# A change to a kernel

A Trainium2 kernel in raw Bass. Each change is traced through the code before it is run; then its result is given, and at the end why.

## The inputs

From the reference program:

~~~python
D_MODEL = 1024
BATCH = 1
SEQ = 1024
DEPTH = 1
DEC_BATCH = 8
DEC_SEQ = 1
PAST_LEN = 8192
PAGE_SIZE = 128
D_CONV = D_MODEL // 2
CONV_W = 31
D_GMLP = D_MODEL // 2
GMLP_HEADS = 8
GMLP_HEAD_DIM = D_GMLP // GMLP_HEADS
CHUNK = 128
IN_W = 2 * D_CONV + 2 * D_GMLP + 2 * D_MODEL
PEER_HEADS = 8
N_KEYS = 128
N_EXPERTS = N_KEYS * N_KEYS
D_KEY = 256
TOPK = 16
PEER_BLOCK = 128
EPS = 1e-6
kernel_name = "hybrid_conv_gmlp_peer_adaln_step"
_drawn_inputs = setup_inputs
def setup_inputs(seed: int = 0) -> dict:
    key = jax.random.key(seed)
    ks = jax.random.split(key, 32)
    def nrm(k, shape, scale):
        return scale * jax.random.normal(k, shape, jnp.float32)
    L = DEPTH
    return {
        "x_prompt": nrm(ks[0], (BATCH, SEQ, D_MODEL), 1.0),
        "x_sample": nrm(ks[1], (DEC_BATCH, DEC_SEQ, D_MODEL), 1.0),
        "state_conv": nrm(ks[2], (DEPTH, DEC_BATCH, CONV_W - 1, D_CONV), 0.5),
        "c_prompt": nrm(ks[3], (BATCH, D_MODEL), 1.0),
        "c_sample": nrm(ks[4], (DEC_BATCH, D_MODEL), 1.0),
        "w_ada": nrm(ks[5], (L, D_MODEL, 6 * D_MODEL), 0.5 * D_MODEL ** -0.5),
        "b_ada": nrm(ks[6], (L, 6 * D_MODEL), 0.02),
        "g_mix": 1.0 + nrm(ks[7], (L, D_MODEL), 0.05),
        "w_in": nrm(ks[8], (L, D_MODEL, IN_W), D_MODEL ** -0.5),
        "w_dw": nrm(ks[9], (L, CONV_W, D_CONV), CONV_W ** -0.5),
        "b_dw": nrm(ks[10], (L, D_CONV), 0.02),
        "g_cn": 1.0 + nrm(ks[11], (L, D_CONV), 0.05),
        "b_cn": nrm(ks[12], (L, D_CONV), 0.02),
        "w_conv_out": nrm(ks[13], (L, D_CONV, D_MODEL), D_CONV ** -0.5),
        "g_v": 1.0 + nrm(ks[14], (L, D_GMLP), 0.05),
        "b_v": nrm(ks[15], (L, D_GMLP), 0.02),
        "w_s": nrm(ks[16], (L, GMLP_HEADS, CHUNK, CHUNK), CHUNK ** -0.5),
        "b_s": 1.0 + nrm(ks[17], (L, GMLP_HEADS, CHUNK), 0.1),
        "w_gmlp_out": nrm(ks[18], (L, D_GMLP, D_MODEL), D_GMLP ** -0.5),
        "w_out": nrm(ks[19], (L, D_MODEL, D_MODEL), D_MODEL ** -0.5),
        "g_ffn": 1.0 + nrm(ks[20], (L, D_MODEL), 0.05),
        "w_q": nrm(ks[21], (L, D_MODEL, PEER_HEADS * D_KEY), D_MODEL ** -0.5),
        "k1": nrm(ks[22], (L, N_KEYS, D_KEY // 2), (D_KEY // 2) ** -0.5),
        "k2": nrm(ks[23], (L, N_KEYS, D_KEY // 2), (D_KEY // 2) ** -0.5),
        "u_tab": nrm(ks[24], (L, N_EXPERTS, D_MODEL), D_MODEL ** -0.5),
        "v_tab": nrm(ks[25], (L, N_EXPERTS, D_MODEL), (PEER_HEADS * TOPK) ** -0.5),
        "g_final": 1.0 + nrm(ks[26], (D_MODEL,), 0.05),
    }
def setup_inputs(seed=0):
    import zlib
    import numpy as np
    out = dict(_drawn_inputs(seed))
    spreads = {}
    factors = {'b_dw': 8.0,
     'g_cn': 8.0,
     'b_cn': 8.0,
     'b_v': 2.855,
     'b_s': 3.538,
     'g_ffn': 8.0,
     'w_q': 4.125,
     'k1': 4.097,
     'k2': 4.193,
     'u_tab': 4.589,
     'v_tab': 4.108}
    for name, (base, spread) in spreads.items():
        noise = np.random.default_rng([zlib.crc32(name.encode()), seed]).standard_normal(out[name].shape)
        drawn = base * np.exp(spread * noise) if base else spread * noise
        out[name] = __import__('jax').numpy.asarray(drawn.astype(out[name].dtype))
    for name, factor in factors.items():
        out[name] = (out[name] * factor).astype(out[name].dtype)
    return out
~~~

## The kernel

This version passes the check below. Parts that the changes do not touch are left out, as marked.

~~~python
from contextlib import ExitStack
import numpy as np
import concourse.bass as bass
from concourse import mybir
D = 1024
NP = 1024
NS = 8
NT = NP + NS
P = 128
KC = D // P
DC = 512
CC = DC // P
W = 31
NB = NP // P
NBT = NB + 1
H = 8
HD = 64
NCH = 2 * H
TOP = 16
NKEY = 128
EPS = 1e-6
ROWS = [16, 8, 5, 4, 3, 2, 2, 2] + [1] * 8
NC = sum(ROWS)
LOW = -3.0e38
NSLOT = H * TOP
RING = 3
PIECE = 2048
NB1 = 4
GW = 520
RB1, RB2 = 6, 8
TICKS = NB1 * NSLOT
HEAVY = 3
FRONT_TICKS = 500
ROUTE_PIECES = 10
ROUTE_EXP = [2 * (ROUTE_PIECES * i + 6) for i in range(NB1 - 1)]
class Group:
    pass
def gap(n):
    for _ in range(n):
        yield
def build(nc, t):
    f32, u32 = mybir.dt.float32, mybir.dt.uint32
    ALU, ACT, AX = mybir.AluOpType, mybir.ActivationFunctionType, mybir.AxisListType
    ctx = ExitStack()
    with ctx:
        def sb(name, shape, dt=f32):
            return ctx.enter_context(nc.sbuf_tensor(name, shape, dt))
        def part(area, at, *shape):
            names = "abc"[:len(shape)]
            spec = "p (%s) -> p %s" % (" ".join(names), " ".join(names))
            return area[:, at:at + int(np.prod(shape))].rearrange(spec, **dict(zip(names, shape)))
# ... lines 52 to 54 left out
        mod_rows = big[0:1 + NS, 0:6 * D]
# ... lines 56 to 60 left out
        AW = 512 + W - 1
# ... lines 62 to 92 left out
        eid = sb("eid", [P, NBT, NSLOT], u32)
        eid_s = sb("eid_s", [P, NSLOT])
# ... lines 95 to 102 left out
        cT = sb("cT", [P, KC, 1 + NS])
        sigc = sb("sigc", [P, KC, 1 + NS])
        bada = sb("bada", [P, 48])
        gmix = sb("gmix", [P, KC])
        gffn = sb("gffn", [P, KC])
        mod = sb("mod", [P, 48, 1 + NS])
        scale1 = sb("scale1", [P, KC, 1 + NS])
        scale2 = sb("scale2", [P, KC, 1 + NS])
# ... lines 111 to 127 left out
        ps = ctx.enter_context(nc.psum_tensor("ps", [P, 8, 512], f32))
        def bank2(b):
            return ps[:, b:b + 2, :].rearrange("p b n -> p (b n)")
        def pair(i):
            return 2 + 2 * (i % 3)
        group_names = """x_in sum_sq mean_sq root xs_ready xT_mm nT_done gate_mm lin_mm sig_a a_done
            u_mm u_done v_mm v_stat v_root v_done sg_mm sg_done conv gb_mm ob_mm sig_b mb_done mean_mm yc sq_act
            var_mm std_act yn_done sig_y y_done ga_mm oa_mm sig_g m_done wo_mm x1_done gt_mm gt_done t2b_mm n2_done
            q_mm q_done s_mm s_done sm_diff sm_exp routes tables out_x1""".split()
        S = {f"{n}{g}": ctx.enter_context(nc.semaphore(f"{n}{g}")) for n in group_names for g in (1, 2)}
        for n in """c_in small_in gfin_in consts masked sigmoid_c silu ada_mm ada_row adaT_mm mod_done
                dve_chain pool_chain dots gelu weights rows_used acc_done acc_read hist_kept x_again
                xb_mm s_dots s_gelu s_weights s_acc idx_ready idxs_ready qs_mm
                x1_back x2_done fin_sq fin_ms fin_root y_ready out_y out_hist out_v""".split():
            S[n] = ctx.enter_context(nc.semaphore(n))
        s_piece = [ctx.enter_context(nc.semaphore(f"piece{i}")) for i in range(RING)]
        s_row = [ctx.enter_context(nc.semaphore(f"rows{i}")) for i in range(RB2)]
        fills = [len(range(r, TICKS, RB1)) if r < RB1 else 0 for r in range(RB2)]
        def width(b):
            return P if b < NB else NS
# ... lines 148 to 164 left out
        def cols(b):
            i = b % 4 if b < NB else 4
            return slice(i * P, i * P + width(b))
        def local(b):
            return b if b < NB1 else b - NB1
        w_in, pieces, first_piece = t["w_in"], [], {}
        for i in range(24):
            pieces.append(("ada", t["w_ada"], i, S["ada_mm"], i + 1))
        for g in (G1, G2):
            ng = g.ng
            first_piece[g.n] = len(pieces)
            for half in range(2):
                pieces.append(("in", w_in, 2 + half, g.S["lin_mm"], 2 * ng * (half + 1)))
                pieces.append(("in", w_in, half, g.S["lin_mm"], 2 * ng * (half + 1)))
            for half in range(2):
                pieces.append(("in", w_in, 4 + half, g.S["u_mm"], 2 * ng * (half + 1)))
            for half in range(2):
                pieces.append(("in", w_in, 6 + half, g.S["v_mm"], g.nb))
            for base, wout, done in ((12, t["w_gmlp_out"], "ob_mm"), (8, t["w_conv_out"], "oa_mm")):
                for col in range(4):
                    if col % 2 == 0:
                        pieces.append(("out", wout, col // 2, g.S[done], 2 * ng * (col + 2)))
                    pieces.append(("in", w_in, base + col, g.S[done], 2 * ng * (col + 1)))
            for i in range(4):
                pieces.append(("wo", t["w_out"], i, g.S["wo_mm"], g.nb * (i + 1)))
            for i in range(8):
                pieces.append(("wq", t["w_q"], i, g.S["q_mm"], 2 * ng * (i + 1)))
        def piece(n):
            k = CC if pieces[n][0] == "out" else KC
            return wring[:, (n % RING) * PIECE:(n % RING + 1) * PIECE].rearrange("p (k n) -> p k n", k=k)
        def norm_steps(g):
            yield from [1] * (g.nb + 7)
            yield from [2] * (2 * g.nb)
# ... lines 198 to 212 left out
        def interleave(peer, front):
            weights = list(front_weights(G2))
            total, spent, at = sum(weights), 0, 0
            for tick in range(TICKS):
                peer(tick)
                while at < len(weights) and spent < total * (tick + 1) / FRONT_TICKS:
                    spent += weights[at]
                    at += 1
                    next(front, None)
            for _ in front:
                pass
        taps_per_step = {g.n: -(-CC * W // (2 * CC * g.ng + 4 * g.nb + 3 * KC * g.ng)) for g in (G1, G2)}
        def x1_again(b):
            return mbuf[:, b * D:(b + 1) * D] if b < NB1 else wring[:, (b - NB1) * D:(b - NB1 + 1) * D]
        gfin = wring[:, 5 * D:6 * D]
        SMALL_IN = 16 * (4 + CC + 2 * H + 2)
        block = ctx.enter_context(nc.Block())
        @block.sync
        def _(sp):
# ... lines 232 to 235 left out
            def load(n):
                kind, src, col, _, _ = pieces[n]
                if n >= RING:
                    done, count = pieces[n - RING][3:]
                    sp.wait_ge(done, count)
                w = 512 if kind == "out" else 256
                sp.dma_start(piece(n), src[:, col * w:(col + 1) * w].rearrange("(k p) n -> p k n", p=P)
                             ).then_inc(s_piece[n % RING], 16)
# ... lines 244 to 258 left out
            def spill(g):
                sp.wait_ge(g.S["x1_done"], 4 * g.nb)
                for b in g.blocks:
                    w = width(b)
                    sp.dma_start(t["x1_rows"][b * P:b * P + w, :], g.xn[0:w, local(b), :]).then_inc(g.S["out_x1"], 16)
# ... lines 264 to 298 left out
            for b in range(NBT):
                w = width(b)
                sp.dma_start(x1_again(b)[0:w, :], t["x1_rows"][b * P:b * P + w, :]).then_inc(S["x1_back"], 16)
            sp.dma_start(gfin, t["g_final"].broadcast_to([P, D])).then_inc(S["gfin_in"], 16)
        @block.tensor
        def _(pe):
            mmul = nc.tensor.matmul
            def arrived(n):
                pe.wait_ge(s_piece[n % RING], 16 * (n // RING + 1))
            def ada_turn(n):
                pe.wait_ge(S["ada_row"], n + 1)
                for j in range(2):
                    at = (2 * n + j) * (1 + NS)
                    mm = nc.tensor.transpose(ps[:, 2, at:at + 1 + NS], mod_rows[:, (2 * n + j) * P:(2 * n + j + 1) * P],
                                             ident[0:1 + NS, 0:1 + NS])
                mm.then_inc(S["adaT_mm"], 1)
            pe.wait_ge(S["silu"], 1)
            pe.wait_ge(S["consts"], 1)
            for n in range(24):
                arrived(n)
                if n >= 4:
                    pe.wait_ge(S["ada_row"], n - 3)
                for c in range(KC):
                    mm = mmul(ps[0:1 + NS, 4 + n % 4, 0:256], cT[:, c, :], piece(n)[:, c, :],
                              start=(c == 0), stop=(c == KC - 1))
                mm.then_inc(S["ada_mm"], 1)
                if n >= 1:
                    ada_turn(n - 1)
            ada_turn(23)
            pe.wait_ge(S["mod_done"], 1)
            def front(g):
                s, tg, ng, nb = g.S, g.tg, g.ng, g.nb
                n = first_piece[g.n]
                def tiles(n, col, gi, out, done, src=nT, k=KC):
                    for c in range(k):
                        mm = mmul(out, piece(n)[:, c, col:col + P], src[:, c, gi * tg:(gi + 1) * tg],
                                  start=(c == 0), stop=(c == k - 1))
                        if c == k - 1:
                            mm.then_inc(done, 1)
                        if c % 4 == 3:
                            yield
                def norm(turn):
                    yield from gap(nb + 7)
                    for i, b in enumerate(g.blocks):
                        w = width(b)
                        pe.wait_ge(s["xs_ready"], turn * nb + i + 1)
                        if i >= 3:
                            pe.wait_ge(s["nT_done"], turn * nb + i - 2)
                        for c in range(KC):
                            mm = nc.tensor.transpose(bank2(pair(i))[:, c * P:c * P + w], xs[0:w, i % 2, c * P:(c + 1) * P],
                                                     ident[0:w, 0:w])
                        mm.then_inc(s["xT_mm"], 1)
                        yield from gap(2)
# ... lines 352 to 384 left out
                                      piece(n + half)[:, c, :], start=(c == 0), stop=(c == KC - 1))
                            if (half, c) == (1, KC - 1):
                                mm.then_inc(s["v_mm"], 1)
                            if c % 4 == 3:
                                yield
                n += 2
                yield from gap(12)
                pe.wait_ge(s["v_done"], nb)
                pe.wait_ge(S["masked"], 1)
                for i, b in enumerate(g.blocks):
                    if i >= 3:
                        pe.wait_ge(s["sg_done"], i - 2)
                    for c in range(CC):
# ... lines 398 to 407 left out
                def branch(n, src, gate_sem, out_sem, done):
                    for i in range(KC * ng):
                        j, gi = i // ng, i % ng
                        if i % (4 * ng) == 0:
                            no = n
                            arrived(no)
                            n += 1
                        if i % (2 * ng) == 0:
                            arrived(n)
                        if i >= 3:
                            pe.wait_ge(s[done], i - 2)
                        yield from tiles(n, (j % 2) * P, gi, ps[:, pair(i), 0:tg], s[gate_sem])
                        yield from tiles(no, (j % 4) * P, gi, ps[:, pair(i) + 1, 0:tg], s[out_sem], src, CC)
                        if i % (2 * ng) == 2 * ng - 1:
                            n += 1
                    yield from gap(5)
                yield from branch(n, uT, "gb_mm", "ob_mm", "mb_done")
                n += 6
                pe.wait_ge(s["conv"], CC * W + (1 if g.n == 2 else 0))
                pe.wait_ge(s["mb_done"], KC * ng)
                for gi in range(ng):
                    for c in range(CC):
                        mm = mmul(ps[:, 2 + gi, 0:tg], onesm[:], yT[:, c, gi * tg:(gi + 1) * tg],
                                  start=(c == 0), stop=(c == CC - 1))
                    mm.then_inc(s["mean_mm"], 1)
                    yield
                yield from gap(6)
                pe.wait_ge(s["sq_act"], ng)
                for gi in range(ng):
                    for c in range(CC):
                        mm = mmul(ps[:, 4 + gi, 0:tg], onesm[:], ysq[:, c, gi * tg:(gi + 1) * tg],
                                  start=(c == 0), stop=(c == CC - 1))
                    mm.then_inc(s["var_mm"], 1)
                    yield
                yield from gap(6)
                yield from gap(5)
                pe.wait_ge(s["y_done"], CC)
                yield from branch(n, yT, "ga_mm", "oa_mm", "m_done")
                n += 6
                pe.wait_ge(s["m_done"], KC * ng)
                for k, bank in ((2, 2), (5, 4)) if g.n == 1 else ((2, None),):
                    for c in range(KC):
                        at = slice(c * P, (c + 1) * P)
                        mm = mmul(bank2(bank or 2)[:, at], mod[:, k * KC + c, 0:1].broadcast_to([P, P]), ident[:],
                                  start=True, stop=True)
                        if g.n == 2:
                            mm = nc.tensor.transpose(bank2(6)[0:NS, at], mod[:, k * KC + c, 1:1 + NS], ident[:])
# ... lines 455 to 521 left out
            def open_acc(b):
                if b >= 1:
                    pe.wait_ge(S["acc_read"], b)
                for half in range(2):
                    mmul(ps[:, half, :], zero[:], zero[:, 0:1].broadcast_to([P, 512]), start=True, stop=False)
            def close_acc():
                for half in range(2):
                    mm = mmul(ps[:, half, :], zero[:], zero[:, 0:1].broadcast_to([P, 512]), start=False, stop=True)
                mm.then_inc(S["acc_done"], 1)
            def value(j, r):
                for half in range(2):
                    mm = mmul(ps[:, half, :], diag[:, j, :], rows[:, r, D + 512 * half:D + 512 * (half + 1)],
                              start=False, stop=False)
                return mm
            def peer(tick):
                if tick == 0:
                    return
                n = tick - 1
                if n % NSLOT == 0:
                    open_acc(n // NSLOT)
                pe.wait_ge(S["weights"], n + 1)
                value(n % 4, n % RB1).then_inc(S["rows_used"], 1)
                if n % NSLOT == NSLOT - 1:
                    close_acc()
# ... lines 546 to 557 left out
            def sample_x(k):
                if k >= 3:
                    pe.wait_ge(S["s_dots"], k - 2)
                for half in range(2):
                    mm = mmul(ps[:, pair(k) + half, :], ident[0:NS, k:k + 1].broadcast_to([NS, P]),
                              xn2[0:NS, 4, 512 * half:512 * (half + 1)], start=True, stop=True)
                mm.then_inc(S["xb_mm"], 1)
# ... lines 565 to 574 left out
            mm.then_inc(S["s_acc"], 1)
        @block.scalar
        def _(act_):
            ac = nc.scalar.activation
            act_.wait_ge(S["c_in"], 64)
            ac(sigc[:], cT[:], ACT.Sigmoid).then_inc(S["sigmoid_c"], 1)
            for n in range(24):
                act_.wait_ge(S["ada_mm"], n + 1)
                ac(mod_rows[:, n * 256:(n + 1) * 256], ps[0:1 + NS, 4 + n % 4, 0:256], ACT.Copy).then_inc(S["ada_row"], 1)
            def front(g):
                s, tg, ng, nb = g.S, g.tg, g.ng, g.nb
                if g.n == 2:
                    yield from gap(2)
                def norm(turn):
                    for i, b in enumerate(g.blocks):
# ... lines 590 to 600 left out
                        if i == 4:
                            act_.wait_ge(s["sum_sq"], turn * nb + 1)
                        ac(out, x, ACT.Square, accum_out=stat[0:w, 0, b:b + 1]).then_inc(s["sum_sq"], 1)
                        yield
                    yield from gap(2)
                    act_.wait_ge(s["mean_sq"], turn + 1)
                    lo, hi = g.blocks[0], g.blocks[-1] + 1
                    ac(stat[:, 1, lo:hi], stat[:, 0, lo:hi], ACT.Sqrt).then_inc(s["root"], 1)
                    yield from gap(5 + 2 * nb)
                if g.n == 2:
                    act_.wait_ge(S["q_mm1"], NCH * G1.ng)
                    act_.wait_ge(S["t2b_mm1"], G1.nb)
                yield from norm(0)
                yield from gap(5)
                for i in range(CC * ng):
# ... lines 616 to 619 left out
                    elif i == 0:
                        act_.wait_ge(s["xT_mm"], nb)
                    ac(sig[:, i % 2, 0:tg], ps[:, pair(i), 0:tg], ACT.Sigmoid).then_inc(s["sig_a"], 1)
                    yield
                yield from gap(5)
                if g.n == 2:
                    act_.wait_ge(S["routes1"], G1.nb)
                for i in range(CC * ng):
                    c, gi = i // ng, i % ng
                    yield
                    act_.wait_ge(s["u_mm"], i + 1)
                    ac(uT[:, c, gi * tg:(gi + 1) * tg], ps[:, 2 + i % 6, 0:tg], ACT.Copy).then_inc(s["u_done"], 1)
                    yield
                yield from gap(5)
                for i in range(nb + 2):
                    yield
                    if i >= 2:
                        b = g.blocks[i - 2]
                        w = width(b)
                        act_.wait_ge(s["v_stat"], i - 1)
                        ac(vroot[0:w, b:b + 1], mv[0:w, b, 1:2], ACT.Sqrt, bias=eps[0:w, :]).then_inc(s["v_root"], 1)
                    yield from gap(3)
                yield from gap(4 + 2 * nb + 5)
                def gates(gate_sem, sig_sem, done):
                    for i in range(KC * ng):
                        yield from gap(2)
                        act_.wait_ge(s[gate_sem], i + 1)
                        if i >= 2:
                            act_.wait_ge(s[done], i - 1)
                        ac(sig[:, i % 2, 0:tg], ps[:, pair(i), 0:tg], ACT.Sigmoid).then_inc(s[sig_sem], 1)
                        yield
                    yield from gap(5)
                yield from gates("gb_mm", "sig_b", "mb_done")
                yield from gap(ng + 3)
                act_.wait_ge(s["yc"], 1)
                if g.n == 2:
                    act_.wait_ge(S["out_v"], 16)
                for gi in range(ng):
                    at = slice(gi * tg, (gi + 1) * tg)
                    ac(ysq[:, :, at], yT[:, :, at], ACT.Square).then_inc(s["sq_act"], 1)
                    yield
                yield from gap(3)
                act_.wait_ge(s["var_mm"], ng)
                for gi in range(ng):
                    ac(rbc[:, gi * tg:(gi + 1) * tg], ps[:, 4 + gi, 0:tg], ACT.Sqrt, bias=eps[:]).then_inc(s["std_act"], 1)
                yield from gap(4)
                act_.wait_ge(s["yn_done"], 1)
                for c in range(CC):
                    ac(ysq[:, c, 0:g.nt], yT[:, c, 0:g.nt], ACT.Sigmoid, scale=cvec[:, 1, c:c + 1],
                       bias=cvec[:, 2, c:c + 1]).then_inc(s["sig_y"], 1)
                yield from gap(7)
                act_.wait_ge(s["mb_done"], KC * ng)
                yield from gates("ga_mm", "sig_g", "m_done")
                act_.wait_ge(s["gt_mm"], 1)
                if g.n == 1:
                    act_.wait_ge(S["adaT_mm"], 24)
                    ac(gt2[:], bank2(4), ACT.Copy)
                else:
                    act_.wait_ge(s["v_done"], nb)
                    act_.wait_ge(s["sg_done"], nb)
                    ac(gts, bank2(6)[0:NS, :], ACT.Copy)
                ac(g.gt1, bank2(2), ACT.Copy).then_inc(s["gt_done"], 1)
                yield from gap(2)
                yield from gap(8 * nb + 3)
# ... lines 684 to 714 left out
            def numerators(g):
                for i, b in enumerate(g.blocks):
                    act_.wait_ge(g.S["sm_diff"], i + 1)
                    ac(gate[:, b, :], gate[:, b, :], ACT.Exp).then_inc(g.S["sm_exp"], 1)
                    yield
# ... lines 720 to 723 left out
            def peer(tick):
                j = tick % 4
                act_.wait_ge(S["dots"], tick + 1)
                ac(gel[:, j:j + 1], act[:, j:j + 1], ACT.Gelu).then_inc(S["gelu"], 1)
                if tick in ROUTE_EXP:
                    next(G1.numerators)
            interleave(peer, front(G2))
            for bb in range(NB - NB1):
                def gelu(q, at):
                    act_.wait_ge(S["dots"], at + 1)
                    ac(gel[:, 2 * q:2 * q + 2], act[:, 2 * q:2 * q + 2], ACT.Gelu).then_inc(S["gelu"], 1)
# ... lines 735 to 757 left out
        def _(pool):
# ... lines 759 to 765 left out
            gp.memset(eye8[:], 0.0).then_inc(S["pool_chain"], 1)
            pool.wait_ge(S["pool_chain"], 1)
            gp.affine_select(out=eye8[:], in_=eye8[:], compare_op=ALU.not_equal, fill=1.0, base=0,
                             pattern=[[1, NS], [-1, NS]], channel_multiplier=0)
            gp.affine_select(out=ident[:], in_=ident[:], compare_op=ALU.not_equal, fill=1.0, base=0,
                             pattern=[[-1, P]], channel_multiplier=1).then_inc(S["consts"], 1)
            pool.wait_ge(S["small_in"], SMALL_IN)
            gp.affine_select(out=wsT, in_=wsT, compare_op=ALU.is_ge, fill=0.0, base=0,
                             pattern=[[0, H], [1, P]], channel_multiplier=-1).then_inc(S["masked"], 1)
            def fetch(r, index, done):
                gp.indirect_dma_start(rows[:, r, :], None, t["experts"],
                                      bass.IndirectOffsetOnAxis(ap=index, axis=0)).then_inc(done, 16)
            for n in range(TICKS):
                b, slot = n // NSLOT, n % NSLOT
                if slot == 0:
                    pool.wait_ge(S["routes1"], b + 1)
                if n >= RB1:
                    pool.wait_ge(S["rows_used"], n - RB1 + 1)
                fetch(n % RB1, eid[:, b, slot:slot + 1], s_row[n % RB1])
            pool.wait_ge(S["rows_used"], TICKS)
            pool.wait_ge(S["q_mm2"], NCH * G2.ng)
            pool.wait_ge(S["routes2"], 1)
            slots = eid[:].rearrange("p b n -> p (b n)")
            gp.tensor_copy(idx[:, 0:2], slots[:, NB1 * NSLOT:NB1 * NSLOT + 2]).then_inc(S["idx_ready"], 1)
            for bb in range(NB - NB1):
                def eight(m, last=False):
                    for q in range(8):
                        if last and q == 7:
                            pool.wait_ge(S["routes2"], bb + 2)
                        pool.wait_ge(S["idx_ready"], m * 8 + (bb * 64 + q + 1))
                        pool.wait_ge(S["rows_used"], m * 8 + (TICKS - RB2 // 2 + bb * 64 + q + 1))
                        nxt, at = 2 * ((q + 1) % 8), m * 16 + ((NB1 + bb) * NSLOT + 2 * q + 2)
                        gp.tensor_copy(idx[:, nxt:nxt + 2], slots[:, bass.ds(at, 2)]).then_inc(S["idx_ready"], 1)
                        for k in range(2):
                            r = (2 * q + k) % RB2
                            fetch(r, idx[:, 2 * q + k:2 * q + k + 1], s_row[r])
# ... lines 802 to 810 left out
        def _(dve):
            v = nc.vector
            k_ = [0]
            def link(ins):
                k_[0] += 1
                ins.then_inc(S["dve_chain"], 1)
                dve.wait_ge(S["dve_chain"], k_[0])
            def rsqrt(lo, hi):
                sq_, root_, out, tmp = (stat[:, i, lo:hi] for i in range(4))
                link(v.reciprocal(out, root_))
                link(v.tensor_tensor(tmp, out, out, ALU.mult))
                link(v.tensor_tensor(tmp, tmp, sq_, ALU.mult))
                link(v.tensor_scalar(tmp, tmp, -0.5, 1.5, ALU.mult, ALU.add))
                link(v.tensor_tensor(out, out, tmp, ALU.mult))
            dve.wait_ge(S["sigmoid_c"], 1)
            v.tensor_tensor(cT[:], cT[:], sigc[:], ALU.mult).then_inc(S["silu"], 1)
            dve.wait_ge(S["adaT_mm"], 24)
            link(v.tensor_tensor(mod[:], ps[:, 2, 0:48 * (1 + NS)].rearrange("p (k n) -> p k n", k=48),
                                 bada[:].unsqueeze(2).broadcast_to([P, 48, 1 + NS]), ALU.add))
            for sc, gg, kk in ((scale1, gmix, 1), (scale2, gffn, 4)):
                last = v.scalar_tensor_tensor(out=sc[:], in0=mod[:, kk * KC:(kk + 1) * KC, :], scalar=1.0,
                                              in1=gg[:].unsqueeze(2).broadcast_to([P, KC, 1 + NS]),
                                              op0=ALU.add, op1=ALU.mult)
            last.then_inc(S["mod_done"], 1)
            dve.wait_ge(S["mod_done"], 1)
            def front(g):
                s, tg, ng, nb = g.S, g.tg, g.ng, g.nb
                lo, hi = g.blocks[0], g.blocks[-1] + 1
                if g.n == 2:
                    yield from gap(4)
                def norm(turn):
                    scale, shift = ((scale1, 0), (scale2, 3))[turn]
                    def scaled(i):
                        w = width(g.blocks[i])
                        if i >= 2:
                            dve.wait_ge(s["xT_mm"], turn * nb + i - 1)
                        x = g.xn if g.n == 1 or turn == 1 else x_first
                        v.tensor_scalar(xs[0:w, i % 2, :], x[0:w, i, :], stat[0:w, 2, lo + i:lo + i + 1], None, ALU.mult
                                        ).then_inc(s["xs_ready"], 1)
                    yield from gap(nb - 1)
                    dve.wait_ge(s["sum_sq"], (turn + 1) * nb)
                    v.tensor_scalar(stat[:, 0, lo:hi], stat[:, 0, lo:hi], 1.0 / D, EPS, ALU.mult, ALU.add
                                    ).then_inc(s["mean_sq"], 1)
                    yield from gap(3)
                    dve.wait_ge(s["root"], turn + 1)
                    rsqrt(lo, hi)
                    yield
                    scaled(0)
                    scaled(1)
                    yield from gap(4)
                    for i, b in enumerate(g.blocks):
                        dve.wait_ge(s["xT_mm"], turn * nb + i + 1)
                        src = bank2(pair(i))
                        if b < NB:
                            for c in range(KC):
                                last = v.tensor_scalar(nT[:, c, cols(b)], src[:, c * P:(c + 1) * P],
# ... lines 867 to 900 left out
                    v.tensor_copy(hist[:], aT[:, :, 512:512 + W - 1]).then_inc(S["hist_kept"], 1)
# ... lines 902 to 908 left out
                def conv(count):
                    for n in range(taps[0], min(taps[0] + count, CC * W)):
                        kk, c = n // CC, n % CC
                        y = yT[:, c, 0:512]
                        if kk == 0:
                            ins = v.tensor_scalar(y, aT[:, c, 0:512], wdw[:, c, 0:1], cvec[:, 0, c:c + 1], ALU.mult, ALU.add)
                        else:
                            dve.wait_ge(s["conv"], before + n - CC + 1)
                            ins = v.scalar_tensor_tensor(out=y, in0=aT[:, c, kk:kk + 512], scalar=wdw[:, c, kk:kk + 1],
                                                         in1=y, op0=ALU.mult, op1=ALU.add)
                        ins.then_inc(s["conv"], 1)
                        taps[0] += 1
                def conv_gap(n):
                    for _ in range(n):
                        conv(taps_per_step[g.n])
                        yield
# ... lines 925 to 995 left out
                    dve.wait_ge(s["sig_y"], c + 1)
                    y = yT[:, c, 0:g.nt]
                    link(v.tensor_scalar(y, y, cvec[:, 1, c:c + 1], cvec[:, 2, c:c + 1], ALU.mult, ALU.add))
                    v.tensor_tensor(y, y, ysq[:, c, 0:g.nt], ALU.mult).then_inc(s["y_done"], 1)
                    yield
                yield from gap(4)
                chain_at = []
                def add_m(i):
                    j, gi = i // ng, i % ng
                    m = mT[:, j, gi * tg:(gi + 1) * tg]
                    dve.wait_ge(S["dve_chain"], chain_at[i])
                    v.tensor_tensor(m, m, prod[:, i % 2, 0:tg], ALU.add).then_inc(s["m_done"], 1)
                for i in range(KC * ng):
                    yield from gap(2)
# ... lines 1010 to 1047 left out
                    def at(x, o, half):
                        return x[0:w, o[0], o[1], 8 * half:8 * half + 8]
# ... lines 1050 to 1095 left out
                    def first(x):
                        return x[:, :, 0, a:a + 1].broadcast_to([P, nb * H, n_]) if a < 8 else x[:, :, 0, 8:16]
                    def second(x):
                        return x[:, :, 1, 0:n_] if a < 8 else x[:, :, 1, 0:1].broadcast_to([P, nb * H, n_])
# ... lines 1100 to 1109 left out
            def route(g, i):
# ... lines 1111 to 1135 left out
                for hp in range(4):
                    p_ = g.posf[:, i * H + 2 * hp:i * H + 2 * hp + 2, :]
                    c_ = g.cid[:, i * H + 2 * hp:i * H + 2 * hp + 2, :]
                    link(v.tensor_tensor(g.eq.rearrange("p h k n -> p (h k) n"),
                                         p_.rearrange("p h k -> p (h k)").unsqueeze(2).broadcast_to([P, 2 * TOP, NC]),
                                         iota[:].unsqueeze(1).broadcast_to([P, 2 * TOP, NC]), ALU.is_equal))
                    link(v.tensor_tensor(g.eq, g.eq, c_.unsqueeze(2).broadcast_to([P, 2, TOP, NC]), ALU.mult))
                    at = slice(2 * hp * TOP, (2 * hp + 2) * TOP)
                    link(v.tensor_reduce(eid_s[:, at].rearrange("p (h k) -> p h k", k=TOP), g.eq, AX.X, ALU.add))
                    if hp == 3:
                        link(v.tensor_copy(eid[:, b, :], eid_s[:]))
                    yield
                dve.wait_ge(s["sm_exp"], i + 1)
                link(v.tensor_reduce(smx[:, 0:H], best, AX.X, ALU.add))
                link(v.reciprocal(smx[:, 0:H], smx[:, 0:H]))
                yield
                v.tensor_tensor(best, best, smx[:, 0:H].unsqueeze(2).broadcast_to([P, H, TOP]), ALU.mult
# ... lines 1153 to 1155 left out
            for _ in front(G1):
                pass
            def dot(j, r, x, turn):
                dve.wait_ge(s_row[r], turn * 16 + 16)
                return v.scalar_tensor_tensor(out=rows[:, r, 0:D], in0=rows[:, r, 0:D], scalar=1.0, in1=x,
                                              op0=ALU.mult, op1=ALU.mult, accum_out=act[:, j:j + 1])
            def weight(j, gate_):
                return v.tensor_scalar(diag[:, j, :], ident[:], gel[:, j:j + 1], gate_, ALU.mult, ALU.mult)
# ... lines 1164 to 1176 left out
                        v.tensor_tensor(xn1[:, b, :], bank2(0), gt2[:], ALU.mult).then_inc(S["acc_read"], 1)
# ... lines 1178 to 1185 left out
                def first_dots(q, turn):
                    for k in range(2):
                        r = (2 * q + k) % RB2
                        last = dot((2 * q + k) % 4, r, x, turn + fills[r])
                    last.then_inc(S["dots"], 1)
                def weigh(gr, q, slot):
                    dve.wait_ge(S["gelu"], gr + (TICKS + 1))
                    dve.wait_ge(S["rows_used"], gr + (TICKS - 1))
                    for k in range(2):
                        last = weight((2 * q + k) % 4, gate[:, b, bass.ds(slot + k, 1)])
                    last.then_inc(S["weights"], 1)
# ... lines 1197 to 1220 left out
                v.tensor_tensor(x, bank2(0), gt2[:], ALU.mult).then_inc(S["acc_read"], 1)
            def sample_weight(k):
                dve.wait_ge(S["s_gelu"], k + 1)
                v.tensor_scalar(wmask[:, k, :], eye8[:, k, :], gel[:, k % 4:k % 4 + 1], gsT[:, k:k + 1],
                                ALU.mult, ALU.mult).then_inc(S["s_weights"], 1)
# ... lines 1226 to 1251 left out
def kernel(**inputs):
# ... lines 1253 to 1255 left out
    def cm(v):
        return v.reshape(-1, P).T
# ... lines 1258 to 1290 left out
    for name, v in ins.items():
        v = np.ascontiguousarray(v)
        arrays[f"in_{name}"] = v
        t[name] = nc.dram_tensor(f"in_{name}", v.shape, mybir.dt.from_np(v.dtype), kind="ExternalInput").ap()
    for name, shape in outs.items():
        t[name] = nc.dram_tensor(name, shape, mybir.dt.float32, kind="ExternalOutput").ap()
    for name, shape in scratch.items():
        t[name] = nc.dram_tensor(name, shape, mybir.dt.float32, kind="Internal").ap()
# ... lines 1299 to 1305 left out
~~~

## The check

Each version is built for the chip and then run in the instruction-level simulator with its race detector on. The run must end, and the outputs must be finite and agree with the reference within bounds. A version can fail by a data race, a semaphore race, a deadlock, NaN or inf, wrong values, a read of memory that it has not written, or a refusal by the build. The simulator fills memory that was never written with NaN and refuses most reads of bytes that still belong to an earlier tile. The race detector takes semaphore waits and drains, with what follows from them, as order. Queue order serves between TensorE's matmuls and transposes, except in the row-tile case below; on another engine it does not order a compute instruction's write after an earlier compute instruction's read, whatever the distance. It also counts as data races, when nothing orders them, two engines on one PSUM bank and 32-partition quadrant, reads included; two matmuls from different row tiles of one tiling mode into one bank and quadrant; and two Pool instructions in which different Q7 cores both read or both write the same 16 partitions, the cores being counted from each operand's start partition. A wait on an engine's compute instruction covers its earlier compute instructions. Most reads of SBUF or PSUM bytes last written under another tensor's name are refused, padding included.

## Change 1, to the kernel above

~~~diff
--- before.py
+++ after.py
@@ -136,7 +136,7 @@
             q_mm q_done s_mm s_done sm_diff sm_exp routes tables out_x1""".split()
         S = {f"{n}{g}": ctx.enter_context(nc.semaphore(f"{n}{g}")) for n in group_names for g in (1, 2)}
         for n in """c_in small_in gfin_in consts masked sigmoid_c silu ada_mm ada_row adaT_mm mod_done
-                dve_chain pool_chain dots gelu weights rows_used acc_done acc_read hist_kept x_again
+                dve_chain pool_chain dots gelu weights rows_used acc_done acc_read hist_kept x_again first_ids
                 xb_mm s_dots s_gelu s_weights s_acc idx_ready idxs_ready qs_mm
                 x1_back x2_done fin_sq fin_ms fin_root y_ready out_y out_hist out_v""".split():
             S[n] = ctx.enter_context(nc.semaphore(n))
@@ -168,8 +168,12 @@
         def local(b):
             return b if b < NB1 else b - NB1
         w_in, pieces, first_piece = t["w_in"], [], {}
-        for i in range(24):
-            pieces.append(("ada", t["w_ada"], i, S["ada_mm"], i + 1))
+        ada_piece = []
+        def ada_pieces(lo, hi):
+            for i in range(lo, hi):
+                ada_piece.append(len(pieces))
+                pieces.append(("ada", t["w_ada"], i, S["ada_mm"], i + 1))
+        ada_pieces(0, 8)
         for g in (G1, G2):
             ng = g.ng
             first_piece[g.n] = len(pieces)
@@ -180,11 +184,15 @@
                 pieces.append(("in", w_in, 4 + half, g.S["u_mm"], 2 * ng * (half + 1)))
             for half in range(2):
                 pieces.append(("in", w_in, 6 + half, g.S["v_mm"], g.nb))
+            if g.n == 1:
+                ada_pieces(8, 16)
             for base, wout, done in ((12, t["w_gmlp_out"], "ob_mm"), (8, t["w_conv_out"], "oa_mm")):
                 for col in range(4):
                     if col % 2 == 0:
                         pieces.append(("out", wout, col // 2, g.S[done], 2 * ng * (col + 2)))
                     pieces.append(("in", w_in, base + col, g.S[done], 2 * ng * (col + 1)))
+                if g.n == 1 and base == 12:
+                    ada_pieces(16, 24)
             for i in range(4):
                 pieces.append(("wo", t["w_out"], i, g.S["wo_mm"], g.nb * (i + 1)))
             for i in range(8):
@@ -309,23 +317,24 @@
                 pe.wait_ge(S["ada_row"], n + 1)
                 for j in range(2):
                     at = (2 * n + j) * (1 + NS)
-                    mm = nc.tensor.transpose(ps[:, 2, at:at + 1 + NS], mod_rows[:, (2 * n + j) * P:(2 * n + j + 1) * P],
+                    mm = nc.tensor.transpose(ps[:, 1, at:at + 1 + NS], mod_rows[:, (2 * n + j) * P:(2 * n + j + 1) * P],
                                              ident[0:1 + NS, 0:1 + NS])
                 mm.then_inc(S["adaT_mm"], 1)
+            def ada(lo, hi):
+                for i in range(lo, hi):
+                    arrived(ada_piece[i])
+                    if i >= 1:
+                        pe.wait_ge(S["ada_row"], i)
+                    for c in range(KC):
+                        mm = mmul(ps[0:1 + NS, 0, 0:256], cT[:, c, :],
+                                  piece(ada_piece[i])[:, c, :], start=(c == 0), stop=(c == KC - 1))
+                    mm.then_inc(S["ada_mm"], 1)
+                    if i > lo:
+                        ada_turn(i - 1)
+                ada_turn(hi - 1)
             pe.wait_ge(S["silu"], 1)
             pe.wait_ge(S["consts"], 1)
-            for n in range(24):
-                arrived(n)
-                if n >= 4:
-                    pe.wait_ge(S["ada_row"], n - 3)
-                for c in range(KC):
-                    mm = mmul(ps[0:1 + NS, 4 + n % 4, 0:256], cT[:, c, :], piece(n)[:, c, :],
-                              start=(c == 0), stop=(c == KC - 1))
-                mm.then_inc(S["ada_mm"], 1)
-                if n >= 1:
-                    ada_turn(n - 1)
-            ada_turn(23)
-            pe.wait_ge(S["mod_done"], 1)
+            ada(0, 8)
             def front(g):
                 s, tg, ng, nb = g.S, g.tg, g.ng, g.nb
                 n = first_piece[g.n]
@@ -388,6 +397,9 @@
                             if c % 4 == 3:
                                 yield
                 n += 2
+                if g.n == 1:
+                    ada(8, 16)
+                    n += 8
                 yield from gap(12)
                 pe.wait_ge(s["v_done"], nb)
                 pe.wait_ge(S["masked"], 1)
@@ -422,7 +434,7 @@
                             n += 1
                     yield from gap(5)
                 yield from branch(n, uT, "gb_mm", "ob_mm", "mb_done")
-                n += 6
+                n += 6 if g.n == 2 else 14
                 pe.wait_ge(s["conv"], CC * W + (1 if g.n == 2 else 0))
                 pe.wait_ge(s["mb_done"], KC * ng)
                 for gi in range(ng):
@@ -431,6 +443,8 @@
                                   start=(c == 0), stop=(c == CC - 1))
                     mm.then_inc(s["mean_mm"], 1)
                     yield
+                if g.n == 1:
+                    ada(16, 20)
                 yield from gap(6)
                 pe.wait_ge(s["sq_act"], ng)
                 for gi in range(ng):
@@ -439,12 +453,14 @@
                                   start=(c == 0), stop=(c == CC - 1))
                     mm.then_inc(s["var_mm"], 1)
                     yield
-                yield from gap(6)
-                yield from gap(5)
+                yield from gap(11)
+                if g.n == 1:
+                    ada(20, 24)
                 pe.wait_ge(s["y_done"], CC)
                 yield from branch(n, yT, "ga_mm", "oa_mm", "m_done")
                 n += 6
                 pe.wait_ge(s["m_done"], KC * ng)
+                pe.wait_ge(S["mod_done"], 2)
                 for k, bank in ((2, 2), (5, 4)) if g.n == 1 else ((2, None),):
                     for c in range(KC):
                         at = slice(c * P, (c + 1) * P)
@@ -578,9 +594,11 @@
             ac = nc.scalar.activation
             act_.wait_ge(S["c_in"], 64)
             ac(sigc[:], cT[:], ACT.Sigmoid).then_inc(S["sigmoid_c"], 1)
-            for n in range(24):
-                act_.wait_ge(S["ada_mm"], n + 1)
-                ac(mod_rows[:, n * 256:(n + 1) * 256], ps[0:1 + NS, 4 + n % 4, 0:256], ACT.Copy).then_inc(S["ada_row"], 1)
+            def ada_rows(lo, hi):
+                for i in range(lo, hi):
+                    act_.wait_ge(S["ada_mm"], i + 1)
+                    ac(mod_rows[:, i * 256:(i + 1) * 256], ps[0:1 + NS, 0, 0:256], ACT.Copy
+                       ).then_inc(S["ada_row"], 1)
             def front(g):
                 s, tg, ng, nb = g.S, g.tg, g.ng, g.nb
                 if g.n == 2:
@@ -606,6 +624,8 @@
                     act_.wait_ge(s["mean_sq"], turn + 1)
                     lo, hi = g.blocks[0], g.blocks[-1] + 1
                     ac(stat[:, 1, lo:hi], stat[:, 0, lo:hi], ACT.Sqrt).then_inc(s["root"], 1)
+                    if g.n == 1 and turn == 0:
+                        ada_rows(0, 8)
                     yield from gap(5 + 2 * nb)
                 if g.n == 2:
                     act_.wait_ge(S["q_mm1"], NCH * G1.ng)
@@ -639,6 +659,8 @@
                         act_.wait_ge(s["v_stat"], i - 1)
                         ac(vroot[0:w, b:b + 1], mv[0:w, b, 1:2], ACT.Sqrt, bias=eps[0:w, :]).then_inc(s["v_root"], 1)
                     yield from gap(3)
+                if g.n == 1:
+                    ada_rows(8, 16)
                 yield from gap(4 + 2 * nb + 5)
                 def gates(gate_sem, sig_sem, done):
                     for i in range(KC * ng):
@@ -651,6 +673,8 @@
                     yield from gap(5)
                 yield from gates("gb_mm", "sig_b", "mb_done")
                 yield from gap(ng + 3)
+                if g.n == 1:
+                    ada_rows(16, 20)
                 act_.wait_ge(s["yc"], 1)
                 if g.n == 2:
                     act_.wait_ge(S["out_v"], 16)
@@ -667,6 +691,8 @@
                 for c in range(CC):
                     ac(ysq[:, c, 0:g.nt], yT[:, c, 0:g.nt], ACT.Sigmoid, scale=cvec[:, 1, c:c + 1],
                        bias=cvec[:, 2, c:c + 1]).then_inc(s["sig_y"], 1)
+                if g.n == 1:
+                    ada_rows(20, 24)
                 yield from gap(7)
                 act_.wait_ge(s["mb_done"], KC * ng)
                 yield from gates("ga_mm", "sig_g", "m_done")
@@ -777,8 +803,10 @@
                                       bass.IndirectOffsetOnAxis(ap=index, axis=0)).then_inc(done, 16)
             for n in range(TICKS):
                 b, slot = n // NSLOT, n % NSLOT
-                if slot == 0:
+                if slot == 0 and b >= 1:
                     pool.wait_ge(S["routes1"], b + 1)
+                if b == 0 and slot % (2 * TOP) == 0:
+                    pool.wait_ge(S["first_ids"], slot // (2 * TOP) + 1)
                 if n >= RB1:
                     pool.wait_ge(S["rows_used"], n - RB1 + 1)
                 fetch(n % RB1, eid[:, b, slot:slot + 1], s_row[n % RB1])
@@ -824,15 +852,16 @@
                 link(v.tensor_tensor(out, out, tmp, ALU.mult))
             dve.wait_ge(S["sigmoid_c"], 1)
             v.tensor_tensor(cT[:], cT[:], sigc[:], ALU.mult).then_inc(S["silu"], 1)
-            dve.wait_ge(S["adaT_mm"], 24)
-            link(v.tensor_tensor(mod[:], ps[:, 2, 0:48 * (1 + NS)].rearrange("p (k n) -> p k n", k=48),
-                                 bada[:].unsqueeze(2).broadcast_to([P, 48, 1 + NS]), ALU.add))
-            for sc, gg, kk in ((scale1, gmix, 1), (scale2, gffn, 4)):
-                last = v.scalar_tensor_tensor(out=sc[:], in0=mod[:, kk * KC:(kk + 1) * KC, :], scalar=1.0,
-                                              in1=gg[:].unsqueeze(2).broadcast_to([P, KC, 1 + NS]),
-                                              op0=ALU.add, op1=ALU.mult)
-            last.then_inc(S["mod_done"], 1)
-            dve.wait_ge(S["mod_done"], 1)
+            def modulation(lo, hi, turn):
+                dve.wait_ge(S["adaT_mm"], hi // 2)
+                link(v.tensor_tensor(mod[:, lo:hi, :],
+                                     ps[:, 1, lo * (1 + NS):hi * (1 + NS)].rearrange("p (k n) -> p k n", n=1 + NS),
+                                     bada[:, lo:hi].unsqueeze(2).broadcast_to([P, hi - lo, 1 + NS]), ALU.add))
+                sc, gg, kk = ((scale1, gmix, 1), (scale2, gffn, 4))[turn]
+                v.scalar_tensor_tensor(out=sc[:], in0=mod[:, kk * KC:(kk + 1) * KC, :], scalar=1.0,
+                                       in1=gg[:].unsqueeze(2).broadcast_to([P, KC, 1 + NS]),
+                                       op0=ALU.add, op1=ALU.mult).then_inc(S["mod_done"], 1)
+                dve.wait_ge(S["mod_done"], turn + 1)
             def front(g):
                 s, tg, ng, nb = g.S, g.tg, g.ng, g.nb
                 lo, hi = g.blocks[0], g.blocks[-1] + 1
@@ -857,6 +886,8 @@
                     yield
                     scaled(0)
                     scaled(1)
+                    if g.n == 1 and turn == 0:
+                        modulation(0, 2 * KC, 0)
                     yield from gap(4)
                     for i, b in enumerate(g.blocks):
                         dve.wait_ge(s["xT_mm"], turn * nb + i + 1)
@@ -999,6 +1030,8 @@
                     v.tensor_tensor(y, y, ysq[:, c, 0:g.nt], ALU.mult).then_inc(s["y_done"], 1)
                     yield
                 yield from gap(4)
+                if g.n == 1:
+                    modulation(2 * KC, 6 * KC, 1)
                 chain_at = []
                 def add_m(i):
                     j, gi = i // ng, i % ng
@@ -1142,8 +1175,9 @@
                     link(v.tensor_tensor(g.eq, g.eq, c_.unsqueeze(2).broadcast_to([P, 2, TOP, NC]), ALU.mult))
                     at = slice(2 * hp * TOP, (2 * hp + 2) * TOP)
                     link(v.tensor_reduce(eid_s[:, at].rearrange("p (h k) -> p h k", k=TOP), g.eq, AX.X, ALU.add))
-                    if hp == 3:
-                        link(v.tensor_copy(eid[:, b, :], eid_s[:]))
+                    link(v.tensor_copy(eid[:, b, at], eid_s[:, at]))
+                    if b == 0:
+                        dve.sem_inc(S["first_ids"], 1)
                     yield
                 dve.wait_ge(s["sm_exp"], i + 1)
                 link(v.tensor_reduce(smx[:, 0:H], best, AX.X, ALU.add))
~~~

### Trace

1. The hunks in order.
 - Adds semaphore `first_ids`.
 - Splits the 24 "ada" pieces into 0-7, 8-15 and 16-23, indexed by `ada_piece`.
 - PE: `ada_turn` moves from bank 2 to bank 1. `ada(lo, hi)` uses bank 0 alone, and the wait on `mod_done` 1 goes.
 - PE front: `ada(8,16)` with `n += 8`, `n += 14` for G1, `ada(16,20)`, `gap(11)`, `ada(20,24)`, and a wait on `mod_done` 2.
 - ACT: `ada_rows(0,8)`, `(8,16)`, `(16,20)` and `(20,24)` inside front(G1).
 - Pool: block 0 waits on `first_ids` at every 32 slots instead of `routes1`.
 - DVE: `modulation(0,16,0)` and `modulation(16,48,1)`.
 - Route: copies `eid_s[:, at]` per `hp`, with `dve.sem_inc` for block 0.

2. Piece numbers. `ada_pieces(0, 8)` gives 0..7, so `first_piece[1]` = 8. The a/gate, u and v pieces are 8..15, the second ada group is 16..23, the gmlp branch 24..29, the third ada group 30..37, and the conv branch 38..43. On PE, `n` starts at 8 and is 16 after v's `n += 2`, then 24. `branch(n, uT...)` uses 24..29 and `n += 14` gives 38. `ada(16,20)` uses 30..33 and `ada(20,24)` uses 34..37. Consumption matches load order.

3. Ring release. `load(38)` waits on piece 35's entry, `ada_mm` >= 22. `load(24)` waits on piece 21, the sixth of the second ada group, at `ada_mm` 14. `load(16)` waits on piece 13, a u piece. `load(30)` waits on piece 27. Each count is raised by the use of that piece, and no piece that is still to be loaded is needed for it. The slot's arrival count, `16 * (n // RING + 1)`, stays tied to the same global number.

4. Bank 0. Trip i=0: no wait, matmul, `ada_mm` 1. ACT's copy waits `i + 1` = 1 and raises `ada_row` to 1. Trip i=1 waits `ada_row` 1 before it writes. Trip i=8 waits `ada_row` 8, which `ada_turn(7)` has already met. Trip i=23 waits 23. PE and ACT therefore alternate on bank 0. The last ACT read is covered by `ada_turn(23)` waiting `ada_row` 24, before `open_acc` writes bank 0.

5. Bank 1. Columns reach 48*9 = 432, under 512. Transposes of turns 0..7 precede `adaT_mm` 8, and the first modulation waits `16 // 2` = 8. Could `ada_turn(8)` write while DVE still reads? DVE issues the scaled, shifted `nT` only after waiting `dve_chain` and `mod_done` 1. PE's `ada(8,16)` follows matmuls on all of `nT`, which cannot run before those `nT` writes, and later `v_mm`. The read is ordered first. A `first_mm` clears bits and not data, as the Trainium skill's PSUM page states, so columns 0..143 and later stay as written.

6. Do banks 0 and 1 clash with front(G1)? Printed uses are `pair(i)` (2..7), `2 + i % 6`, `2 + gi`, `4 + gi`, `bank2(2)`, `bank2(4)` and `bank2(6)`. The v, sg and q uses are left out. The same front code serves G2 while the accumulator holds banks 0 and 1, so any unconditional use there would already break the accumulator. Removing PE's old `mod_done` wait also costs nothing visible, since bank 2 and banks 4..7 no longer hold ada data.

7. Start-up order. ACT does the squares, waits `mean_sq`, issues the root, then `ada_rows(0,8)`. DVE does `silu` first, then `mean_sq`, `root`, `scaled(0)`, `scaled(1)`, then modulation. PE in `ada(0,8)` needs `silu`, `consts`, arrivals and `ada_row`. No cycle appears among these three. One new dependence exists: `ada_row` 1 now needs the x rows to have arrived, and `load(4)` waits `ada_mm` 2, which needs `ada_row` 1. If SP issued x after `load(4)`, that would be a hang. Those SP lines are left out, so this stays a risk and not a finding.

8. Second group. ACT's v loop ends with `v_root`, then `ada_rows(8,16)`. Those roots depend on `v_mm`, which PE raises before `ada(8,16)`. PE afterwards waits `v_done`, which DVE can reach from `v_root`. No cycle.

9. Third group, first half. PE: `mean_mm` is raised, then `ada(16,20)`. ACT: `gates` for gb, then `ada_rows(16,20)`, then the wait on `yc`. `gates` needs only `gb_mm` and `mb_done`, both before that point on PE. `sq_act` comes after the rows on ACT and after the ada call on PE. Orders agree.

10. Third group, second half. PE raises `var_mm`, then runs `ada(20,24)` before waiting `y_done`. ACT waits `var_mm`, then `yn_done`, issues `sig_y`, then `ada_rows(20,24)`. DVE raises `y_done` from `sig_y`, then waits `adaT_mm` 24. PE reaches turn 23 without needing DVE's m phase. This closes as well.

11. Values. `scale1` uses `mod` columns 8..15 and shift uses 0..7, both inside 0..15. `scale2` uses 32..39, its shift 24..31 and the gates 16..23 and 40..47, all inside 16..47. The first PE reader of a gate waits `mod_done` 2. DVE's second norm comes after its own wait on `mod_done` 2. `bada`, `gmix` and `gffn` are still read behind `sigmoid_c`, which follows `c_in` 64, the only printed wait that could cover their arrival before too.

12. `mod_rows` is `big[0:9, 0:6D]` and now lives through the middle of front(G1). Is another live buffer on those bytes? The layout lines are left out. If `rows` lies there, its fetches begin only after `first_ids`, after DVE's wait on `adaT_mm` 24, which covers PE's last read of `mod_rows`. Earlier ACT square output would be ordered before `ada_rows` by `sum_sq`, `mean_sq`. Whether a G1-only buffer sits there is not shown.

13. Early fetch. For hp=0 the copy fills `eid[:, 0, 0:32]`. `link` waits for completion, then `sem_inc` gives `first_ids` 1. Pool's thresholds at slots 0, 32, 64, 96 are 1, 2, 3, 4, matching the four `hp` trips. The trailing-nop hazard on the PSUM page does not apply, since the chain wait stands between the copy and the increment. DVE's later slices are disjoint from the columns being read. Only DVE raises `first_ids`.

14. Did `routes1` 1 protect more? Block 0's remaining work is the softmax normalisation on `best` and `smx`. `ROUTE_EXP` places the numerators of three G1 blocks inside the ticks, so that scratch already coexists with fetched rows for blocks 1..3. Blocks 1..3 still wait on `routes1` 2, 3, 4. The extra links raise `k_` in Python with the count itself, and `chain_at` is filled after the new modulation.

15. Weighing. G2's yield counts are unchanged, as 6 + 5 = 11, and all ada calls inside `front` are guarded by `g.n == 1`. No printed line yields a failure. The riskiest new access is ACT's write of `mod_rows` into `big` mid-front, closed as far as shown by the wait on `adaT_mm` 24 ahead of every later row fetch. The leading possible fault is a hang from SP's hidden x-load order, then a hidden alias of `big`. The forecast is a pass.

Verdict before the run: it passes the check (chance of passing: 77 in 100).

### Result

The version passed the check.

## Why change 1 passed

A near version failed with a data race:

~~~text
PsumBankConflict: PSUM bank conflict (core 0): Activation READ(ps) and the earlier PE WRITE(ps) both use PSUM bank 0, partitions 0-31, and nothing orders them: the earlier instruction is PE instruction #16 and engine Activation is only synchronized with PE instructions through #8.
Prior Instruction I-329 :  PE Matmult out=[dt.float32@ps_set+256:[[4096, 9], [1, 256]]] in=[dt.float32@wring_set+3840:[[6144, 128], [1, 256]], dt.float32@cT_set+63:[[72, 128], [1, 9]]] start_tensor_calc=False stop_tensor_calc=True tile_size=(128, 32) tile_position=(0, 0)  update:S[ada_mm]++1
[cut]
~~~

From that version to this one:

~~~diff
--- before.py
+++ after.py
@@ -324,8 +324,8 @@
                 for i in range(lo, hi):
                     arrived(ada_piece[i])
-                    if i >= 2:
-                        pe.wait_ge(S["ada_row"], i - 1)
+                    if i >= 1:
+                        pe.wait_ge(S["ada_row"], i)
                     for c in range(KC):
-                        mm = mmul(ps[0:1 + NS, 0, (i % 2) * 256:(i % 2 + 1) * 256], cT[:, c, :],
+                        mm = mmul(ps[0:1 + NS, 0, 0:256], cT[:, c, :],
                                   piece(ada_piece[i])[:, c, :], start=(c == 0), stop=(c == KC - 1))
                     mm.then_inc(S["ada_mm"], 1)
@@ -598,5 +598,5 @@
                 for i in range(lo, hi):
                     act_.wait_ge(S["ada_mm"], i + 1)
-                    ac(mod_rows[:, i * 256:(i + 1) * 256], ps[0:1 + NS, 0, (i % 2) * 256:(i % 2 + 1) * 256], ACT.Copy
+                    ac(mod_rows[:, i * 256:(i + 1) * 256], ps[0:1 + NS, 0, 0:256], ACT.Copy
                        ).then_inc(S["ada_row"], 1)
             def front(g):
~~~

The easiest place to break is PSUM bank 0, which every ada product now shares. PE writes `ps[0:1 + NS, 0, 0:256]` and ACT copies the same bytes out. PE's `if i >= 1: pe.wait_ge(S["ada_row"], i)` holds product i until ACT has finished copy i-1. ACT's `act_.wait_ge(S["ada_mm"], i + 1)` holds copy i until product i is complete. The two engines therefore strictly alternate.

The near version gave each product its own half of the bank, `(i % 2) * 256`, and waited only for `i - 1` from `i >= 2`. The bytes stayed apart, but product 1 had no wait on ACT's copies. The message shows this: an Activation read of bank 0 against a PE Matmult writing `ps_set+256`, the odd half, with `update:S[ada_mm]++1`, and Activation synchronised with PE only through #8. With eight matmuls per product, #16 is the last matmul of product 1, as its operands `wring_set+3840` (piece 1, c = 7) and `cT_set+63` (c = 7) confirm. Synchronisation through #8 is what the wait on `ada_mm` 1 gives, so the read is copy 0.

The deciding rule is in the check's text, the message and the Trainium skill's PSUM page: two engines on one bank and 32-partition quadrant need an order whatever the columns. The passing kernel before the change used bank `4 + n % 4` with `ada_row` at `n - 3`, so concurrent products had separate banks.

On a chip. No chip run of this version is shown, and a pass in the simulator leaves that open.

The trace in hindsight. The forecast was right. Step 4 decided it: it ran the `ada_row` and `ada_mm` counts and found strict alternation on bank 0.

Step 7's numbers hold: "`load(4)` waits `ada_mm` 2, which needs `ada_row` 1". RING is 3, so `load(4)` waits on piece 1, count 2, and product 1 does need `ada_row` 1. `load(3)` waits `ada_mm` 1, which needs no `ada_row`.

Steps 6, 7, 12 and 14 rested on left-out lines or on inference: the banks in hidden front code, SP's x-load order, the bytes of `big`, and the scratch of the softmax. The pass settles these for the simulator.

To carry over. When a change puts a producer on TensorE and a reader on another engine into one PSUM bank and 32-partition quadrant, check that the producer's wait covers the read just before it; splitting the bank by columns does not allow double-buffering.
